# A change to a kernel

A Trainium2 kernel in Tile. Each change is traced through the code before it is run; then its result is given, and at the end why.

## The inputs

From the reference program:

~~~python
D_MODEL = 1024
BATCH = 1
SEQ = 512
DEPTH = 2
A_GROUPS = 8
A_GROUP_DIM = 64
A_WIDTH = A_GROUPS * A_GROUP_DIM
A_CHUNK = 128
B_HEADS = 8
B_HEAD_DIM = 64
B_WIDTH = B_HEADS * B_HEAD_DIM
B_BRANCHES = ((128, 1), (512, 4), (2048, 16))
B_BLOCK = 128
C_HEADS = 4
C_DK = 128
C_DV = 256
C_GATE_RANK = 16
C_TAU = 16.0
C_CHUNK = 64
D_FF = 2816
CONV_W = 3
EPS = 1e-6
NEG = -1e30
N_EVEN = (DEPTH + 1) // 2
N_ODD = DEPTH // 2
EVEN_IN = 2 * A_WIDTH + 3 * B_WIDTH
ODD_IN = 2 * C_HEADS * C_DK + 2 * C_HEADS * C_DV + C_GATE_RANK
N_HEADS_ATTN = 8
HEAD_DIM = 64
N_KV_GROUPS = 2
HEADS_PER_GROUP = N_HEADS_ATTN // N_KV_GROUPS
D_ATTN = N_HEADS_ATTN * HEAD_DIM
D_KV = N_KV_GROUPS * HEAD_DIM
D_CONV = D_MODEL - D_ATTN
CONV_WIDTH = 3
CMP_BLOCK = 32
CMP_STRIDE = 16
CMP_OVERLAP = CMP_BLOCK // CMP_STRIDE
CMP_HIDDEN = 256
SEL_BLOCK = 64
SEL_RATIO = SEL_BLOCK // CMP_STRIDE
N_SELECT = 16
WINDOW = 512
Q_BLOCK = 128
ROPE_THETA = 500000.0
ROPE_DIM = HEAD_DIM // 4
NEG_INF = -1e30
def setup_inputs(seed=0):
    out = dict(first_inputs(seed))
    for name, value in second_inputs(seed + 1).items():
        if name != "x":
            out[name + "_2"] = value
    return out
def setup_inputs(seed=0):
    import zlib
    import numpy as np
    out = dict(_drawn_inputs(seed))
    spreads = {}
    factors = {'ev_a_ln_b': 8.0,
     'ev_q_g': 5.195,
     'ev_k_g': 4.489,
     'ffn_conv_b': 4.357,
     'cmp_pe_k_2': 8.0,
     'cmp_pe_v_2': 2.941,
     'ffn2_norm_post_2': 2.714}
    for name, (base, spread) in spreads.items():
        noise = np.random.default_rng([zlib.crc32(name.encode()), seed]).standard_normal(out[name].shape)
        drawn = base * np.exp(spread * noise) if base else spread * noise
        out[name] = __import__('jax').numpy.asarray(drawn.astype(out[name].dtype))
    for name, factor in factors.items():
        out[name] = (out[name] * factor).astype(out[name].dtype)
    return out
~~~

## The kernel

This version passes the check below. Parts that the changes do not touch are left out, as marked.

~~~python
from contextlib import ExitStack
import heapq
import math
import concourse.bass as bass
import concourse.tile as tile
from concourse import mybir
F32 = mybir.dt.float32
F32R = mybir.dt.float32r
I32 = mybir.dt.int32
AF = mybir.ActivationFunctionType
ALU = mybir.AluOpType
AX = mybir.AxisListType
S = 512
D = 1024
NT = 4
KB = 8
FF = 2816
FB = 22
EPS = 1e-6
def rows(ap, n):
    return bass.AP(tensor=ap.tensor, offset=ap.offset, ap=[[0, 128], [1, n]])
HALF = [slice(0, 512), slice(512, 1024)]
def tok(t):
    return slice(t * 128, t * 128 + 128)
class Core:
    def __init__(self, ctx, tc):
        self.tc, self.nc = tc, tc.nc
        pool = lambda name, **k: ctx.enter_context(tc.tile_pool(name=name, **k))
        self.const = pool("const", bufs=1)
        self.res = pool("res", bufs=1)
        self.arena = pool("arena", bufs=1)
        self.wraw = pool("wraw", bufs=2)
        self.wsp = pool("wsp", bufs=11)
        self.tmp = pool("tmp", bufs=2)
        self.tiny = pool("tiny", bufs=3)
        self.diag = pool("diag", bufs=3)
        self.psum = pool("psum", bufs=8, space=bass.MemoryType.PSUM)
        self.mhalf = self.const.tile([128, 1], F32, name="mhalf")
        self.nc.vector.memset(self.mhalf, -0.5)
        self.x = [self.res.tile([128, D], F32, name=f"x{t}") for t in range(NT)]
        self.clk, self.seq, self.queue, self.inside = 0.0, 0, [], False
    def after(self, us, fn, tag=None):
        self.seq += 1
        heapq.heappush(self.queue, (self.clk + us, self.seq, tag, fn))
    def pop(self):
        fn = heapq.heappop(self.queue)[3]
        was, self.inside = self.inside, True
        fn()
        self.inside = was
    def tick(self):
        while not self.inside and self.queue and self.queue[0][0] <= self.clk:
            self.pop()
    def ensure(self, tag):
        while any(e[2] == tag for e in self.queue):
            self.pop()
    def flush(self):
        while self.queue:
            self.pop()
    def mm(self, out, a, b, start, stop, us=None, loose=False):
        r = self.nc.tensor.matmul(out, a, b, start=start, stop=stop, skip_group_check=loose)
        n = 1
        for d in b.shape[1:]:
            n *= d
        self.clk += us if us is not None else max(n, 128) * 0.42e-3
        self.tick()
        return r
    def tr(self, out, src):
        self.clk += 0.213
        self.nc.tensor.transpose(out, src, self.ident)
        self.tick()
    def mm3(self, out, a, b, start, stop):
        self.mm(out, a[0], b[0], start, False)
        self.mm(out, a[0], b[1], False, False)
        return self.mm(out, a[1], b[0], False, stop)
    def bank(self, shape=(128, 512)):
        return self.psum.tile(list(shape), F32, name="ps")
    def big(self, shape, dtype=F32, name="big"):
        return self.arena.tile(list(shape), dtype, name=name, tag="big", bufs=4)
    def mid(self, shape, dtype=F32, name="mid"):
        return self.arena.tile(list(shape), dtype, name=name, tag="mid", bufs=7)
    def small(self, n, name="sm"):
        return self.arena.tile([128, n], F32, name=name, tag="sm", bufs=1)
    def load(self, ap, shape):
        raw = self.wraw.tile(list(shape), F32, name="raw")
        self.nc.sync.dma_start(raw, ap)
        return raw
    def split_to(self, hi, lo, src):
        self.nc.scalar.copy(hi, src)
        self.nc.vector.tensor_sub(lo, src, hi.bitcast(F32))
    def piece(self, src):
        hi = self.wsp.tile(list(src.shape), F32R, name="wh")
        lo = self.wsp.tile(list(src.shape), F32R, name="wl")
        self.split_to(hi, lo, src)
        return hi, lo
    def rstd(self, ss, n, w, k=1.0):
        nc = self.nc
        r = self.tiny.tile([128, w], F32, name="rstd")
        nc.vector.tensor_scalar(r, ss, 1.0 / (n * k * k), EPS / (k * k), op0=ALU.mult, op1=ALU.add)
        nc.gpsimd.tensor_tensor(r, r, self.mhalf.to_broadcast([128, w]), op=ALU.pow)
        return r
    def new_xt(self):
        self.xh = self.big([128, KB, S], F32R, "xth")
        self.xl = self.big([128, KB, S], F32R, "xtl")
    def put_x(self, t, b, ps):
        dst = (slice(None), slice(4 * b, 4 * b + 4), tok(t))
        self.split_to(self.xh[dst], self.xl[dst], ps)
    def inv(self, ss, eps):
        nc = self.nc
        m = self.tiny.tile([128, 1], F32, name="rstd")
        nc.vector.tensor_scalar(m, ss[:, 0:1], ss[:, 1:2], eps, op0=ALU.add, op1=ALU.add)
        nc.gpsimd.tensor_tensor(m, m, self.mhalf, op=ALU.pow)
        return m
    def norm_in(self, t, g, wait, put, acc=None):
        nc = self.nc
        x = self.x[t]
        acc = acc or [self.bank() for _ in range(2)]
        xp = self.tmp.tile([128, D], F32, name="xn")
        ss = self.tiny.tile([128, 2], F32, name="ss2")
# ... lines 119 to 123 left out
        dg = self.diag.tile([128, 128], F32, name="dg")
        self.normed = nc.vector.tensor_scalar(dg, self.ident, r, None, op0=ALU.mult).ins
        def pe():
            for b in range(2):
                ps = self.bank((128, 4, 128))
                for j in range(4):
                    self.mm(ps[:, j], xp[:, tok(4 * b + j)], dg, True, True, us=0.213)
                put(t, b, ps)
        self.after(wait, pe, ("xt", t))
    def new_forms(self):
        self.sums = []
        self.raw4 = self.big([128, 4, 4, 256], F32, "raw4")
        self.forms = {}
        for n in ("11", "12", "22", "s1", "s2", "s3", "s4"):
            f = self.mid([128, 2, 4, 256], F32R, "f" + n)
            self.forms[n] = f[:, 0], f[:, 1]
    def put_forms(self, t, b, ps):
# ... lines 141 to 143 left out
        def form(n, src):
            self.split_to(self.forms[n][0][:, :, c], self.forms[n][1][:, :, c], src)
# ... lines 146 to 151 left out
        else:
            a21 = self.a21
            form("22", ps)
            def sums():
                nc.vector.tensor_add(q[2], ps, q[2])
                form("s1", q[2])
                nc.vector.tensor_sub(q[3], q[2], q[0])
                form("s2", q[3])
                nc.vector.tensor_sub(q[0], q[0], a21)
                form("s3", q[0])
                nc.gpsimd.tensor_sub(q[1], q[1], q[3])
                form("s4", q[1])
            self.sums.append(sums)
    def need_x(self, *ts):
        for t in ts:
            self.ensure(("xt", t))
    def outproj(self, wd, n, part, late, finish, order=None):
        acc = [[self.bank() for _ in range(2)] for _ in range(NT)]
        hs, ws, raw = [], [], None
        def step(t, k):
            for b in range(2):
                self.mm3(acc[t][b], (hs[k][0][:, tok(t)], hs[k][1][:, tok(t)]), ws[k][b], k == 0, k == n - 1)
        for k in range(n):
            f = order[k] if order else k
            if k % 2 == 0:
                raw = self.load(wd[f * 128:f * 128 + 256].rearrange("(k p) c -> p k c", p=128), (128, 2, D))
            ws.append([self.piece(raw[:, k % 2, HALF[b]]) for b in range(2)])
            hs.append(part(f))
            if k < n - late:
                for t in range(NT):
                    step(t, k)
        finish.start()
        for t in range(NT):
            for k in range(n - late, n):
                step(t, k)
            finish(t, acc[t])
    def proj_tok(self, w, c0, n, evac, tok_outer=False):
        ws = []
        for q in range(2):
            raw = self.load(w[q * 512:q * 512 + 512, c0:c0 + n].rearrange("(k p) c -> p k c", p=128), (128, 4, n))
            ws += [self.piece(raw[:, r]) for r in range(4)]
        def step(ps, t, k):
            self.mm3(ps[:, :n], (self.xh[:, k, tok(t)], self.xl[:, k, tok(t)]), ws[k], k == 0, k == KB - 1)
        if tok_outer:
            for t in range(NT):
                self.need_x(t)
                ps = self.bank()
                for k in range(KB):
                    step(ps, t, k)
                    yield
                evac(t, ps)
        else:
            self.need_x(*range(NT))
            ps = [self.bank() for _ in range(NT)]
            for k in range(KB):
                for t in range(NT):
                    step(ps[t], t, k)
                    yield
            for t in range(NT):
                evac(t, ps[t])
    def proj_feat(self, w, c0, n, evac):
        self.need_x(*range(NT))
        raw = self.load(w[:, c0:c0 + n].rearrange("(k p) c -> p k c", p=128), (128, KB, n))
        w2 = [self.piece(raw[:, 4 * q:4 * q + 4]) for q in range(2)]
        ps = self.bank()
        for k in range(KB):
            self.mm3(ps[:n], [w[:, k % 4] for w in w2[k // 4]], (self.xh[:, k], self.xl[:, k]), k == 0, k == KB - 1)
            yield
        evac(ps)
    def ffn(self, wg, wu, wd, finish, conv=None, late=4):
        nc, tc = self.nc, self.tc
        h3 = [self.big([128, 8, S], F32, f"h{j}") for j in range(3)]
        gr = self.big([128, 4, 2, S], F32, "gr")
        if conv is not None:
            cw = self.small(4 * FB).rearrange("p (j f) -> p j f", j=4)
            nc.sync.dma_start(cw, conv)
        X = self.forms
        def hp(p):
            return h3[p // 4][:, 2 * (p % 4):2 * (p % 4) + 2]
        def weights(w, p):
            raw = self.load(w[:, p * 256:p * 256 + 256].rearrange("(k p) c -> p k c", p=128), (128, KB, 256))
# ... lines 233 to 238 left out
            nc.gpsimd.tensor_sub(b21, b11, b21)
            def rest():
                for i, src in ((6, b11), (7, b12), (3, b22)):
                    r[i] = self.piece(src)
            return r, b21, rest
        def prod(bank, c0, form, w, start):
            f = X[form]
            out = bank[:, c0:c0 + 256]
            for k in range(4):
                a, b = (w[0][:, k], w[1][:, k]), (f[0][:, k], f[1][:, k])
                self.mm(out, a[0], b[0], start and k == 0, False, loose=True)
                self.mm(out, a[0], b[1], False, False, loose=True)
                self.mm(out, a[1], b[0], False, k == 3, loose=True)
        todo = [(w, n, p) for p in range(FB // 2) for n, w in ((0, wg), (1, wu))]
        live, ahead = {}, 2
        def quad(d, j, e):
            return d[:, j].rearrange("p (a e c) -> p a e c", a=2, e=2)[:, :, e]
        def half(bank, e):
            return bank[:, 256 * e:256 * e + 256].rearrange("p (a c) -> p a c", a=2)
        def first(m):
            w, n, p = todo[m]
            r, b21, rest = weights(w, p)
            s = live[m] = Unit(w=r, b21=b21, rest=rest, a=self.bank(), c=self.bank())
            s.d = hp(p) if n else gr[:, p % 4]
            s.q = [[quad(s.d, j, e) for j in range(2)] for e in range(2)]
            prod(s.a, 0, "11", r[1], True)
            nc.scalar.copy(s.q[0][0], half(s.a, 0))
            prod(s.c, 0, "12", r[2], True)
            nc.vector.tensor_add(s.q[0][0], half(s.c, 0), s.q[0][0])
        def second(m):
            s = live[m]
            s.w[4] = self.piece(s.b21)
            prod(s.c, 256, "22", s.w[4], True)
        def middle(m):
            s = live[m]
            s.rest()
            s.b = self.bank()
            prod(s.b, 0, "s1", s.w[5], True)
# ... lines 277 to 284 left out
        def last(m):
# ... lines 286 to 294 left out
            else:
                c = self.tmp.tile([128, 2, S], F32, name="xn")
                for j in range(2):
                    f = 2 * p + j
                    nc.scalar.activation(c[:, j], g[:, j], AF.Identity, bias=cw[:, 3, f:f + 1], scale=cw[:, 2, f:f + 1])
                    for e in (1, 2):
                        nc.vector.scalar_tensor_tensor(c[:, j, e:], g[:, j, :S - e], cw[:, 2 - e, f:f + 1], c[:, j, e:],
                                                       op0=ALU.mult, op1=ALU.add)
                nc.scalar.activation(g, c, AF.Silu)
# ... lines 304 to 321 left out
        def part(f):
            q = jit[f // 2 % 2][:, f % 2]
            self.split_to(q[:, 0], q[:, 1], h3[f // 8][:, f % 8])
            return q[:, 0], q[:, 1]
        self.outproj(wd, FB, part, late, finish)
    def stack_q(self, q2, t, pt):
        nc = self.nc
        for e in range(2):
            src = pt[e * 64:e * 64 + 64]
            nc.scalar.copy(q2[0:64, e::2, tok(t)], src)
            nc.vector.tensor_sub(q2[64:128, e::2, tok(t)], src, q2[0:64, e::2, tok(t)].bitcast(F32))
    def attend(self, units, mask8, srings, prings, depth=3, fill=None, share=0.0):
        nc = self.nc
        ns, np_ = len(srings), len(prings)
        def scores(m, u):
            n = max(256, (u.i + 1) * 128)
            ps = self.bank()
            self.mm(ps[:, :n], u.q, u.kh[:, :n], True, False)
            self.mm(ps[:, :n], u.q, u.kl[:, :n], False, True)
            s = srings[m % ns]
            nm = self.tiny.tile([128, 1], F32, name="nm")
            den = self.tiny.tile([128, 1], F32, name="den")
# ... lines 344 to 347 left out
            rec = self.tiny.tile([128, 1], F32, name="rec")
            nc.vector.reciprocal(rec, den)
            dg = self.diag.tile([128, 128], F32, name="dg")
            if u.gate is None:
                nc.gpsimd.tensor_scalar(dg, self.ident, rec, None, op0=ALU.mult)
            else:
                nc.gpsimd.tensor_scalar(dg, self.ident, rec, u.gate, op0=ALU.mult, op1=ALU.mult)
            return lambda: probs(m, u, s, dg)
        def probs(m, u, s, dg):
            pt = self.bank()
            for j in range(u.i + 1):
                self.mm(pt[:, tok(j)], s[:, tok(j)], dg, True, True, us=0.213)
            hi, lo = prings[m % np_]
            n = (u.i + 1) * 128
            self.split_to(hi[:, :n], lo[:, :n], pt[:, :n])
            return lambda: values(u, hi, lo)
        def values(u, hi, lo):
            po = u.out()
            dst = po.tile[:64, tok(u.i)]
            with ExitStack() as st:
                if po.last is not None:
                    st.enter_context(self.tc.issue_after(po.last.ins))
                for j in range(u.i + 1):
# ... lines 371 to 373 left out
                    po.last = self.mm(dst, vl, hi[:, tok(j)], False, u.stop and j == u.i, us=0.056)
            if u.done is not None:
                u.done()
        s1, s2 = [], []
        def turn():
            if s1:
                s2.append(s1.pop(0)())
            if len(s2) > 1 or not s1:
                s2.pop(0)()
            if fill is not None:
                fill(share)
        for m, u in enumerate(units):
            if u.before is not None:
                u.before()
            s1.append(scores(m, u))
            if len(s1) >= depth:
                turn()
        while s1 or s2:
            turn()
class Finish:
    def __init__(self, k, post=None, scale=1.0, pre=None, out=None, forms=False):
        self.k, self.post, self.scale, self.pre, self.out, self.forms = k, post, scale, pre, out, forms
        self.fresh, self.mix = True, None
    def start(self):
        self.buf = self.k.big([128, 2, D], F32, "gains")
        for e, g in enumerate((self.post, self.pre)):
            if g is not None:
                self.k.nc.sync.dma_start(self.buf[:, e], rows(g, D))
    def __call__(self, t, acc):
        k, nc = self.k, self.k.nc
        x = k.x[t]
        if self.mix is not None:
            yc, rs = self.mix
            for b in range(2):
# ... lines 408 to 412 left out
        else:
            post = self.buf[:, 0]
            sq = k.tmp.tile([128, D], F32, name="xn")
            ss = k.tiny.tile([128, 2], F32, name="ss2")
# ... lines 417 to 422 left out
            for b in range(2):
                nc.vector.scalar_tensor_tensor(x[:, HALF[b]], acc[b], r, x[:, HALF[b]], op0=ALU.mult, op1=ALU.add)
                if self.out is not None:
                    nc.sync.dma_start(self.out[tok(t), HALF[b]], x[:, HALF[b]])
        if self.out is None:
            if self.fresh:
                (k.new_forms if self.forms else k.new_xt)()
                self.fresh = False
            k.norm_in(t, self.buf[:, 1], 6 if self.post is not None else 4,
                      k.put_forms if self.forms else k.put_x, acc)
class Bank:
    def __init__(self, tile):
        self.tile, self.last = tile, None
class Unit:
    def __init__(self, **k):
        self.gate = self.done = self.before = None
        self.start = self.stop = True
        self.__dict__.update(k)
def go(gen):
    for _ in gen:
        pass
def even_mixer(k, p, late, finish):
# ... lines 445 to 460 left out
    aT = k.mid([128, NT, 512], F32, "aT")
    go(k.proj_tok(p["w_in"], 0, 512, lambda t, ps: nc.scalar.activation(ug[:, t], ps, AF.Gelu), tok_outer=True))
    def ev_v(t, ps):
        g = k.tmp.tile([128, 512], F32, name="xn")
        nc.scalar.activation(g, ps, AF.Gelu)
        st = k.tiny.tile([128, 6], F32, name="st")
        mv = k.tiny.tile([128, 2], F32, name="mv")
        nc.vector.bn_stats(st, g)
        nc.vector.bn_aggr(mv, st)
        r = k.rstd(mv[:, 1:2], 1.0, 1)
        nc.vector.tensor_scalar(g, g, mv[:, 0:1], r, op0=ALU.subtract, op1=ALU.mult)
        nc.vector.tensor_mul(g, g, lg)
        nc.vector.tensor_add(g, g, lb)
        k.split_to(vnh[:, t], vnl[:, t], g)
    go(k.proj_tok(p["w_in"], 512, 512, ev_v, tok_outer=True))
    wsr = k.load(p["wsT"], (128, 8, 128))
    nc.vector.tensor_mul(wsr, wsr, low.unsqueeze(1).to_broadcast([128, 8, 128]))
    ws = [k.piece(wsr[:, 4 * q:4 * q + 4]) for q in range(2)]
    def chunk(f):
# ... lines 480 to 486 left out
        def pe():
            pt = k.bank()
            for t in range(NT):
                k.tr(pt[:, tok(t)], ug[:, t, tok(f)])
            nc.scalar.copy(aT[:, f], pt)
        k.after(3, pe, "a")
    for f in range(4):
        k.after(8 + 3 * f, lambda f=f: chunk(f), "a")
    q2 = k.big([128, 8, S], F32R, "q2")
    kn = k.mid([128, NT, 8, 64], F32, "kn")
    def qk_norm(ps, g, dst):
        p3 = ps.rearrange("p (h c) -> p h c", h=8)
        sq = k.tmp.tile([128, 512], F32, name="xn")
        nc.scalar.activation(sq, ps, AF.Square)
        ss = k.tiny.tile([128, 8], F32, name="ss8")
        nc.vector.reduce_sum(ss, sq.rearrange("p (h c) -> p h c", h=8), axis=AX.X)
        r = k.rstd(ss, 64, 8)
        nc.vector.tensor_mul(dst, p3, r.unsqueeze(2).to_broadcast([128, 8, 64]))
        nc.vector.tensor_mul(dst, dst, g.unsqueeze(1).to_broadcast([128, 8, 64]))
    def ev_q(t, ps):
        qn = k.tmp.tile([128, 8, 64], F32, name="xn")
        qk_norm(ps, gq, qn)
        def pe():
            pt = k.bank((128, 4, 128))
            for j in range(4):
                k.tr(pt[:, j], qn[:, 2 * j:2 * j + 2])
            k.stack_q(q2, t, pt)
        k.after(4, pe, "q")
    go(k.proj_tok(p["w_in"], 1024, 512, ev_q))
    go(k.proj_tok(p["w_in"], 1536, 512, lambda t, ps: qk_norm(ps, gk, kn[:, t])))
    vhl = k.big([128, 2, NT, 512], F32R, "vhl")
    vh, vl = vhl[:, 0], vhl[:, 1]
    go(k.proj_tok(p["w_in"], 2048, 512, lambda t, ps: k.split_to(vh[:, t], vl[:, t], ps)))
    k.flush()
    oT = k.mid([128, NT, 512], F32, "oT")
    khr = k.mid([128, NT, S], F32R, "khr")
    klr = k.mid([128, NT, S], F32R, "klr")
    srb = k.big([128, KB, S], F32, "srb")
    prb = k.big([128, KB, S], F32R, "prb")
    def keys(h):
        kd = k.tmp.tile([128, NT, 2, 64], F32, name="xn")
        nc.gpsimd.tensor_copy(kd, kn[:, :, h].unsqueeze(2).to_broadcast([128, NT, 2, 64]))
        def pe():
            pk = k.bank()
            for t in range(NT):
                k.tr(pk[:, tok(t)], kd[:, t])
            k.split_to(khr[:, h % 4], klr[:, h % 4], pk)
        return pe
    units, kf = [], {}
    for h in range(8):
        po = Bank(None)
        def out(po=po):
            if po.tile is None:
                po.tile = k.bank()
            return po
        def done(po=po, h=h):
            b = (h % 2) * 64
            nc.scalar.copy(oT[b:b + 64, h // 2], po.tile[:64])
        for i in range(NT):
            u = Unit(q=q2[:, h, tok(i)], kh=khr[:, h % 4], kl=klr[:, h % 4], i=i, out=out,
                     v=lambda j, h=h: (vh[:, j, h * 64:h * 64 + 64], vl[:, j, h * 64:h * 64 + 64]))
            if i == 3:
                u.done = done
            if i == 0 and h < 7:
                u.before = lambda h=h: kf.update({h + 1: keys(h + 1)})
            if i == 2 and h < 7:
                u.before = lambda h=h: kf[h + 1]()
            units.append(u)
    keys(0)()
    k.attend(units, mask8, [srb[:, j] for j in range(8)], [(prb[:, j], prb[:, 4 + j]) for j in range(4)])
    hs = k.big([128, 8, S], F32R, "hs")
    def part(f):
        hh, hl = hs[:, f % 4], hs[:, 4 + f % 4]
        k.split_to(hh, hl, aT[:, f] if f < 4 else oT[:, f - 4])
        return hh, hl
    k.outproj(p["w_out"], 8, part, late, finish)
def gla_mixer(k, p, late, finish):
    nc, tc = k.nc, k.tc
    SC = 128 ** -0.5
    v = k.big([128, NT, D], F32, "v")
    wa = k.tmp.tile([16, 512], F32, name="xn")
    nc.sync.dma_start(wa, p["w_a2"])
    sm = k.small(4 + 16)
    bat = sm[:, 0:4]
    dec = sm[:, 4:20].rearrange("p (h t) -> p h t", h=4)
    nc.sync.dma_start(bat, p["ba"])
    def ev_v(t, ps, c):
        nc.scalar.copy(v[:, t, c:c + 512], ps)
    go(k.proj_tok(p["w_in"], 1024, 512, lambda t, ps: ev_v(t, ps, 0), tok_outer=True))
    b = k.mid([128, 4, S], F32, "b")
    la = k.mid([128, 4, S], F32, "la")
    ga = k.tmp.tile([16, S], F32, name="xn")
    def ev_ga(ps):
        nc.scalar.copy(ga, ps[:16])
        k.after(2, log_a, "ga")
    def log_a():
        pre = []
# ... lines 584 to 591 left out
        for h in range(4):
            for t in range(NT):
                nc.vector.tensor_tensor_scan(b[:, h, tok(t)], k.ones.to_broadcast([128, 128]), la[:, h, tok(t)], 0.0,
                                             op0=ALU.mult, op1=ALU.add)
    go(k.proj_feat(p["w_in"], 3072, 16, ev_ga))
    go(k.proj_tok(p["w_in"], 1536, 512, lambda t, ps: ev_v(t, ps, 512)))
    k.ensure("ga")
    qt = k.mid([128, 4, S], F32, "qt")
    kt = k.mid([128, 4, S], F32, "kt")
# ... lines 601 to 604 left out
    def exps(h):
        bh = b[:, h].rearrange("p (t c) -> p t c", t=NT)
        d = k.tmp.tile([128, NT, 128], F32, name="xn")
        d2 = k.tmp.tile([128, NT, 128], F32, name="xn")
# ... lines 609 to 615 left out
        nc.gpsimd.tensor_copy(dec[:, h], bh[:, :, 127])
        return d, d2, f, bh
    def ev_q(ps, h):
        d, d2, f, bh = e[h]
        p3 = ps.rearrange("p (t c) -> p t c", t=NT)
        q3 = qt[:, h].rearrange("p (t c) -> p t c", t=NT)
        nc.vector.scalar_tensor_tensor(q3, p3, SC, d, op0=ALU.mult, op1=ALU.mult)
        nc.vector.scalar_tensor_tensor(bh, p3, SC, bh, op0=ALU.mult, op1=ALU.mult)
        k.split_to(qsh[:, h], qsl[:, h], b[:, h])
    def ev_k(ps, h):
        d, d2, f, bh = e[h]
        p3 = ps.rearrange("p (t c) -> p t c", t=NT)
        nc.vector.tensor_mul(kt[:, h].rearrange("p (t c) -> p t c", t=NT), p3, d2)
        nc.vector.tensor_mul(ks[:, h].rearrange("p (t c) -> p t c", t=NT), p3, f)
    for h in range(4):
        e[h] = exps(h)
        go(k.proj_feat(p["w_in"], tok(h).start, 128, lambda ps: ev_q(ps, h)))
        go(k.proj_feat(p["w_in"], 512 + tok(h).start, 128, lambda ps: ev_k(ps, h)))
    rr = k.big([128, 2, NT, 512], F32, "r")
    r = [rr[:, c] for c in range(2)]
    for c in range(2):
        go(k.proj_tok(p["w_in"], 2048 + 512 * c, 512, lambda t, ps: nc.scalar.activation(r[c][:, t], ps, AF.Silu)))
    k.flush()
    H = k.big([128, KB * S], F32R, "H")
    L = k.big([128, KB * S], F32R, "L")
# ... lines 641 to 643 left out
    nc.sync.dma_start(low, p["low"])
    cut = lambda c, n: (H[:, c:c + n], L[:, c:c + n])
    def scores(t):
        ps = k.bank((128, 4, 128))
        for h in range(4):
            k.mm(ps[:, h], kt[:, h, tok(t)], qt[:, h, tok(t)], True, True, us=0.22)
        am = k.tmp.tile([128, 4, 128], F32, name="xn")
        nc.gpsimd.memset(am, 0.0)
        nc.vector.copy_predicated(am, low.bitcast(I32).unsqueeze(1).to_broadcast([128, 4, 128]), ps)
        k.split_to(*[a.rearrange("p (h c) -> p h c", h=4) for a in cut(3072 + 512 * (t % 2), 512)], am)
    def keys(t):
        ps = k.bank()
        for h in range(4):
            k.tr(ps[:, tok(h)], ks[:, h, tok(t)])
        k.split_to(*cut(1024 + 512 * (t % 2), 512), ps)
    def vals(t):
        k.split_to(*cut(0, 1024), v[:, t])
    def update(t):
        for g in range(2):
            ps = k.bank((128, 2, 256))
            for h in (2 * g, 2 * g + 1):
                c = 1024 + 512 * (t % 2) + 128 * h
                k.mm3(ps[:, h - 2 * g], cut(c, 128), cut(256 * h, 256), True, True)
                if t == 0:
                    nc.vector.tensor_copy(st[:, h], ps[:, h - 2 * g])
                else:
                    nc.vector.scalar_tensor_tensor(st[:, h], st[:, h], dec[:, h, t:t + 1], ps[:, h - 2 * g],
                                                   op0=ALU.mult, op1=ALU.add)
    def outs(t):
        for g in range(2):
# ... lines 674 to 680 left out
            y = k.tmp.tile([128, 2, 256], F32, name="xn")
            ss = k.tiny.tile([128, 2], F32, name="ss2")
# ... lines 683 to 691 left out
    def turn(t):
        if not out:
            oh = k.big([128, KB, S], F32R, "oh")
            out["h"] = [oh[:, 0:4], oh[:, 4:8]]
            out["l"] = k.big([128, KB, S], F32R, "ol")
        for g in range(2):
            ps = k.bank((128, 4, 128))
            for j in range(4):
                k.tr(ps[:, j], r[g][:, t, tok(j)])
            k.split_to(out["h"][g][:, :, tok(t)], out["l"][:, 4 * g:4 * g + 4, tok(t)], ps)
# ... lines 702 to 704 left out
    for t in range(NT):
# ... lines 706 to 714 left out
        if t == NT - 1:
            for j in range(NT):
                turn(j)
    k.outproj(p["w_out"], 8, lambda f: (out["h"][f // 4][:, f % 4], out["l"][:, f]), late, finish)
NCMP = 31
def rope_tables(k, pos, inv_freq):
    nc = k.nc
    c16 = k.const.tile([128, NT, 16], F32, name="c16")
    s16 = k.const.tile([128, NT, 16], F32, name="s16")
    pi = k.tmp.tile([128, NT], I32, name="xn")
# ... lines 725 to 730 left out
    nc.vector.tensor_mul(ang, pf.unsqueeze(2).to_broadcast([128, NT, 8]), fr.unsqueeze(1).to_broadcast([128, NT, 8]))
    big = 1.5 * 2.0 ** 23
    nc.vector.tensor_scalar(q, ang, 1.0 / (2 * math.pi), None, op0=ALU.mult)
    nc.vector.tensor_scalar(q, q, big, None, op0=ALU.add)
    nc.vector.tensor_scalar(q, q, -big, None, op0=ALU.add)
    rest, part = 2 * math.pi, ang
    for bits in (5, 13, 21, None):
        c = rest if bits is None else math.floor(rest * 2.0 ** bits) / 2.0 ** bits
        rest -= c
        nc.vector.scalar_tensor_tensor(r, q, -c, part, op0=ALU.mult, op1=ALU.add)
        part = r
    lim = 3.1415925
    nc.vector.tensor_scalar(r, r, -lim, lim, op0=ALU.max, op1=ALU.min)
    nc.scalar.activation(s16[:, :, 8:16], r, AF.Sin)
    nc.vector.tensor_scalar(s16[:, :, 0:8], s16[:, :, 8:16], -1.0, None, op0=ALU.mult)
# ... lines 746 to 748 left out
    nc.vector.tensor_copy(c16[:, :, 8:16], c16[:, :, 0:8])
    return c16, s16
def hybrid_mixer(k, p, cs, late, finish):
    nc, tc = k.nc, k.tc
    w_in = p["w_in"]
    c16, s16 = cs
    cst = k.mid([128, 2048], F32, "cst")
    at = [0]
    def cell(*sh):
        n = math.prod(sh)
        c = cst[:, at[0]:at[0] + n]
        at[0] += n
        if len(sh) > 1:
            names = "abcd"[:len(sh)]
            c = c.rearrange(f"p ({' '.join(names)}) -> p {' '.join(names)}", **dict(zip(names, sh)))
        return c
    small = {}
    for n, sh in (("pe", (2, 16)), ("cw", (3, 4)), ("gn", (8,)), ("cm", (NT, NCMP)), ("rv", (1,)), ("causal", (640,))):
        small[n] = cell(*sh)
        nc.sync.dma_start(small[n], p[n])
    causal = small["causal"]
    w2k, w2v = cell(2, 2, 64), cell(2, 64)
    for e in range(2):
# ... lines 772 to 777 left out
    k2 = k.mid([128, 4, S], F32, "k2")
    kkt = k.big([128, 2, 4, S], F32R, "kk")
    vvt = k.mid([128, 2, NT, 2, 128], F32R, "vv")
    kk, vv = (kkt[:, 0], kkt[:, 1]), (vvt[:, 0], vvt[:, 1])
    misc = k.mid([128, 2048], F32, "misc")
    pc = misc[:, 0:1024].rearrange("p (g s) -> p g s", g=2)
    ring = [misc[:, 1024 + 256 * e:1280 + 256 * e] for e in range(4)]
    kds = [z.rearrange("p (g e c) -> p g e c", g=2, e=2) for z in ring]
    scs = [z.rearrange("p (h n) -> p h n", h=8) for z in ring]
    count = [0]
    def rope(x, t, nh):
        a, b = ra[:, :nh], rb[:, :nh]
        g = nc.gpsimd
        bc = lambda z, c0, c1: z[:, t, c0:c1].unsqueeze(1).to_broadcast([128, nh, c1 - c0])
        g.tensor_mul(a, x[:, :, 0:16], bc(c16, 0, 16))
        g.tensor_mul(b[:, :, 0:8], x[:, :, 8:16], bc(s16, 0, 8))
        g.tensor_mul(b[:, :, 8:16], x[:, :, 0:8], bc(s16, 8, 16))
        g.tensor_add(x[:, :, 0:16], a, b)
    def keys(t, src, kind):
        kd = kds[count[0] % 4]
        count[0] += 1
        nc.scalar.copy(kd, src.rearrange("p (g c) -> p g c", g=2).unsqueeze(2).to_broadcast([128, 2, 2, 64]))
        rope(kd.rearrange("p g e c -> p (g e) c"), t, 4)
        def pe():
            ps = k.bank((128, 4, 128))
            for g in range(2):
                k.tr(ps[:, g], kd[:, g])
            k.split_to(kk[0][:, 2 * kind:2 * kind + 2, tok(t)], kk[1][:, 2 * kind:2 * kind + 2, tok(t)],
                       ps[:, :2])
        k.after(3, pe, ("kk", t))
    def ev_b(t, ps):
        cd = k.tmp.tile([128, 4, 2, 64], F32, name="xn")
        nc.scalar.copy(cd, ps[:, 0:256].rearrange("p (g c) -> p g c", g=4).unsqueeze(2).to_broadcast([128, 4, 2, 64]))
        def pe():
            pk = k.bank((128, 4, 128))
            for c in range(4):
                k.tr(pk[:, c], cd[:, c])
            c0 = t * 128
            nc.scalar.copy(k2[0:64, :, c0:c0 + 128], pk[0:64])
            e = 1 if t == 0 else 0
            nc.vector.tensor_copy(k2[64:128, :, c0 + e - 1:c0 + 127], pk[64:128, :, e:])
        k.after(1.5, pe, "k2")
        keys(t, ps[:, 256:384], 0)
        k.split_to(vv[0][:, t, 0], vv[1][:, t, 0], ps[:, 384:512])
    go(k.proj_tok(w_in, 512, 512, ev_b, tok_outer=True))
    flat = {}
    def flats(kind):
        f = k.tmp.tile([128, 16, 2, NCMP], F32, name="xn")
        for g in range(2):
            for u in range(2):
                src = k2[:, 2 * kind + g, 16 * u:496 + 16 * u].rearrange("p (n l e) -> p l n e", n=NCMP, l=8)
                nc.vector.tensor_add(f[:, 8 * u:8 * u + 8, g], src[:, :, :, 0],
                                     small["pe"][:, kind, 8 * u:8 * u + 8].unsqueeze(2).to_broadcast([128, 8, NCMP]))
        dst = k.mid([128, 16, 2, 2 * NCMP], F32R, "flat")
        k.split_to(dst[:, :, 0], dst[:, :, 1], f.rearrange("p l g n -> p l (g n)"))
        flat[kind] = dst
    def flats2():
        k.ensure("k2")
        flats(0)
        flats(1)
    k.after(4, flats2, "fl")
    def ev_c(t, ps):
        keys(t, ps[:, 0:128], 1)
        k.split_to(vv[0][:, t, 1], vv[1][:, t, 1], ps[:, 128:256])
        nc.scalar.activation(gs[:, t], ps[:, 256:280], AF.Exp, scale=-1.0)
        nc.vector.tensor_scalar(gs[:, t], gs[:, t], 1.0, None, op0=ALU.add)
        nc.vector.reciprocal(gs[:, t], gs[:, t])
    go(k.proj_tok(w_in, 1024, 280, ev_c, tok_outer=True))
    def ev_a(t, ps):
        rq = k.tmp.tile([128, 8, 64], F32, name="xn")
        nc.scalar.copy(rq, ps.rearrange("p (h c) -> p h c", h=8))
        def raw():
            pt = k.bank((128, 4, 128))
            for j in range(4):
                k.tr(pt[:, j], rq[:, 2 * j:2 * j + 2])
            nc.scalar.copy(qr[:, :, tok(t)], pt)
            rope(rq, t, 8)
            k.after(3, turned, ("q", t))
        def turned():
            pt = k.bank((128, 4, 128))
            for j in range(4):
                k.tr(pt[:, j], rq[:, 2 * j:2 * j + 2])
            k.stack_q(q2, t, pt)
        k.after(1, raw, ("q", t))
    q2 = k.big([128, 8, S], F32R, "q2")
    qr = k.mid([128, 4, S], F32, "qr")
    go(k.proj_tok(w_in, 0, 512, ev_a, tok_outer=True))
    k.ensure("fl")
    nc.gpsimd.memset(kc, 0.0)
    def hidden(kind, w1):
        ps = k.bank()
        for q in range(2):
            raw = k.load(w1[q * 1024:q * 1024 + 1024].rearrange("(l p) c -> p l c", p=128), (128, 8, 256))
            for r in range(4):
                w = k.piece(raw[:, 2 * r:2 * r + 2])
                for l in range(2):
                    m = 8 * q + 2 * r + l
                    f = flat[kind][:, m].rearrange("p e c -> p (e c)")
                    k.mm(ps[:124, :256], f, w[0][:, l], m == 0, False)
                    k.mm(ps[:124, :256], f, w[1][:, l], False, m == 15)
                    yield
        h = k.tmp.tile([124, 256], F32, name="xn")
        nc.scalar.copy(h, ps[:124, :256])
        k.after(2, lambda: turned_h(kind, h), "pc")
    def turned_h(kind, h):
        ps = k.bank((128, 2, 2, 62))
        for c in range(2):
            k.clk += 0.21
            nc.tensor.transpose(ps[:, c].rearrange("p e n -> p (e n)"), h[:, tok(c)], k.ident[:124, :124])
        nc.scalar.copy(hk, ps[:, :, 0])
        nc.vector.tensor_add(hk, ps[:, :, 1], hk)
        v = nc.vector
        v.tensor_mul(hu, hk, hk)
        v.tensor_scalar(hu, hu, 0.044715, 1.0, op0=ALU.mult, op1=ALU.add)
        v.tensor_mul(hu, hu, hk)
        nc.scalar.activation(hu, hu, AF.Exp, scale=-2 * (2 / math.pi) ** 0.5)
        v.tensor_scalar(hu, hu, 1.0, None, op0=ALU.add)
        v.reciprocal(hu, hu)
        if kind == 0:
            v.tensor_mul(hk, hk, hu)
        else:
            hv = k.tmp.tile([128, 2, 2, 4, 32], F32, name="xn")
            nc.gpsimd.memset(hv, 0.0)
            for a in range(4):
                v.tensor_mul(hv[:, :, :, a, 0:NCMP], hk.rearrange("p c (g n) -> p c g n", g=2),
                             hu.rearrange("p c (g n) -> p c g n", g=2))
        k.after(7, comp_k if kind == 0 else lambda: comp_v(hv), "pc")
    def comp_k():
        ps = k.bank((128, 2, NCMP))
        for c in range(2):
            k.mm(ps, w2k[:, c], hk[:, c], c == 0, c == 1, us=0.21)
        nc.vector.tensor_copy(kc[0:64, :, 0:NCMP], ps[0:64])
        nc.scalar.copy(kc[64:128, :, NCMP:62], ps[64:128])
        for t in range(NT):
            k.after(2.5 + 2 * t, lambda t=t: comp_scores(t), "pc")
    def comp_v(hv):
        for g in range(2):
            ps = k.bank()
            for c in range(2):
                k.mm(ps[:, :64], hv[:, c, g], w2v[:, c], c == 0, c == 1, us=0.43)
            nc.vector.tensor_copy(vc[:, g], ps[:, :64])
    def comp_scores(t):
        ps = k.bank((128, 4, 128))
        for j in range(4):
            k.mm(ps[:, j, 0:62], qr[:, j, tok(t)], kc[:, j // 2], True, True, us=0.21)
        sc = scs[t]
        nc.gpsimd.memset(sc[:, :, NCMP:32], 0.0)
        s4 = sc.rearrange("p (j e) n -> p j e n", j=4)[:, :, :, 0:NCMP]
        nc.vector.tensor_add(s4, ps[:, :, 0:62].rearrange("p j (e n) -> p j e n", e=2),
                             small["cm"][:, t].unsqueeze(1).unsqueeze(1).to_broadcast([128, 4, 2, NCMP]))
        s3 = sc[:, :, 0:NCMP]
        mx = k.tiny.tile([128, 8], F32, name="mx")
        nc.vector.reduce_max(mx, s3, axis=AX.X)
        nc.vector.tensor_sub(s3, s3, mx.unsqueeze(2).to_broadcast([128, 8, NCMP]))
        nc.scalar.activation(s3, s3, AF.Exp, scale=0.125)
        den = k.tiny.tile([128, 8], F32, name="den8")
        nc.vector.reduce_sum(den, s3, axis=AX.X)
        nc.vector.reciprocal(den, den)
        nc.vector.tensor_mul(den, den, gs[:, t].rearrange("p (h b) -> p h b", b=3)[:, :, 0])
        if t == 0:
            nc.vector.tensor_scalar(den, den, small["rv"], None, op0=ALU.mult)
        nc.vector.tensor_mul(s3, s3, den.unsqueeze(2).to_broadcast([128, 8, NCMP]))
        def turn():
            ps = k.bank((128, 2, 128))
            for g in range(2):
                k.tr(ps[:, g], sc[:, 4 * g:4 * g + 4])
            nc.scalar.copy(pc[:, :, tok(t)], ps)
        k.after(6, turn, "pc")
    def others():
        yield from hidden(0, p["w1_k"])
        yield from hidden(1, p["w1_v"])
        yield from conv_steps(k, p, small["cw"], small["gn"], w_in)
    rest = others()
    def fill(us):
        end = k.clk + us
        while k.clk < end:
            if next(rest, 0) is None:
                continue
            break
    p["sq"] = misc[:, 1536:2048]
    oT = k.mid([128, 4, S], F32, "oT")
    oq = misc[:, 1024:1536]
    pr = k.mid([128, 4, S], F32R, "pr")
    sr = k.mid([128, 4, S], F32, "sr")
    units, dones = [], []
    for h in range(8):
        g, b = h // 4, (h % 2) * 64
        po = Bank(None)
        def out(po=po):
            if po.tile is None:
                po.tile = k.bank()
            return po
        def done(po=po, h=h, g=g, b=b):
            a = 32 * (h % 4)
            with tc.issue_after(po.last.ins):
                k.mm(po.tile[:64], vc[a:a + 32, g], pc[a:a + 32, g], False, True, us=0.86)
            nc.scalar.copy(oT[b:b + 64, h // 2], po.tile[:64])
            if h % 2:
                squares(k, oq, oT[:, h // 2], h == 1)
        def both(last=done, h=h):
            dones.append(last)
            if h % 2:
                k.ensure("pc")
                while dones:
                    dones.pop(0)()
        for i in range(NT):
            for kind in range(2):
                u = Unit(q=q2[:, h, tok(i)], kh=kk[0][:, 2 * kind + g], kl=kk[1][:, 2 * kind + g], i=i, out=out,
                         gate=gs[:, i, 3 * h + 1 + kind:3 * h + 2 + kind], start=False, stop=False,
                         v=lambda j, kind=kind, g=g: tuple(z[:, j, kind, g * 64:g * 64 + 64] for z in vv))
                if i == 0 and kind == 0:
                    u.start = True
                if h == 0 and kind == 0:
                    u.before = lambda i=i: (k.ensure(("q", i)), k.ensure(("kk", i)))
                if i == NT - 1 and kind == 1:
                    u.done = both
                units.append(u)
    k.attend(units, causal, [sr[:, j] for j in range(4)], [(pr[:, 2 * j], pr[:, 2 * j + 1]) for j in range(2)],
             fill=fill, share=1.2)
    go(rest)
    k.flush()
    hs = k.big([128, 4, 2, S], F32R, "hs")
    ss = k.bank()
    for t in range(NT):
        k.mm(ss[:, t:t + 1], oq[:, tok(t)], k.ones, True, True, us=0.06)
    finish.mix = p["yc"], k.rstd(ss[:, 0:NT], 512, NT)
    def part(f):
        gained(k, hs[:, f], oT[:, f], small["gn"][:, f:f + 1])
        return hs[:, f, 0], hs[:, f, 1]
    k.outproj(p["w_out"], 4, part, late, finish)
def gained(k, dst, src, g):
    k.nc.scalar.activation(dst[:, 0], src, AF.Copy, scale=g)
    k.nc.vector.scalar_tensor_tensor(dst[:, 1], src, g, dst[:, 0].bitcast(F32), op0=ALU.mult, op1=ALU.subtract)
def squares(k, acc, src, first):
    if first:
        k.nc.scalar.activation(acc, src, AF.Square)
    else:
        sq = k.tmp.tile([128, S], F32, name="xn")
        k.nc.scalar.activation(sq, src, AF.Square)
        k.nc.gpsimd.tensor_add(acc, acc, sq)
def conv_steps(k, p, cw, gn, w_in):
    nc = k.nc
    cv = k.mid([128, 4, S], F32, "cv")
    for f in range(4):
        keep = {}
        def ev(ps, n):
            keep[n] = ps
        yield from k.proj_feat(w_in, 1816 + 128 * f, 128, lambda ps: ev(ps, "c"))
        u = k.tmp.tile([128, S], F32, name="xn")
        nc.scalar.copy(u, keep["c"])
        yield from k.proj_feat(w_in, 2328 + 128 * f, 128, lambda ps: ev(ps, "x"))
        nc.vector.tensor_mul(u, keep["x"], u)
        y = cv[:, f]
        nc.scalar.activation(y, u, AF.Copy, scale=cw[:, 2, f:f + 1])
        for j in (1, 2):
            nc.vector.scalar_tensor_tensor(y[:, j:], u[:, :S - j], cw[:, 2 - j, f:f + 1], y[:, j:],
                                           op0=ALU.mult, op1=ALU.add)
        yield from k.proj_feat(w_in, 1304 + 128 * f, 128, lambda ps: ev(ps, "b"))
        nc.vector.tensor_mul(y, keep["b"], y)
        for e in ((), (0, 1), (2,), (3,))[f]:
            squares(k, p["sq"], cv[:, e], e == 0)
    yc = p["yc"] = k.big([128, NT, D], F32, "yc")
    hc = k.big([128, 4, 2, S], F32R, "hc")
    ws, rs = [], []
    for e in range(2):
        raw = k.load(p["w_out"][512 + 256 * e:768 + 256 * e].rearrange("(k p) c -> p k c", p=128), (128, 2, D))
        ws += [[k.piece(raw[:, j, HALF[b]]) for b in range(2)] for j in range(2)]
    for f in range(4):
        gained(k, hc[:, f], cv[:, f], gn[:, 4 + f:5 + f])
    def norm():
        ss = k.bank()
        for t in range(NT):
            k.mm(ss[:, t:t + 1], p["sq"][:, tok(t)], k.ones, True, True, us=0.06)
        rs.append(k.rstd(ss[:, 0:NT], 512, NT))
    k.after(3, norm, "cn")
    for t in range(NT):
        for b in range(2):
            ps = k.bank()
            for f in range(4):
                k.mm3(ps, (hc[:, f, 0, tok(t)], hc[:, f, 1, tok(t)]), ws[f][b], f == 0, f == 3)
                yield
            k.ensure("cn")
            nc.scalar.activation(yc[:, t, HALF[b]], ps, AF.Copy, scale=rs[0][:, t:t + 1])
LATE = 4
DEPTH = 2
FFN_N = ("w_gate", "w_up", "w_down")
def program(tc, a, out):
    with ExitStack() as ctx:
# ... lines 1066 to 1069 left out
        k.ident = k.const.tile([128, 128], F32, name="ident")
        nc.sync.dma_start(k.ident, a["ident"])
        k.ones = k.const.tile([128, 1], F32, name="ones")
# ... lines 1073 to 1078 left out
        for l in range(DEPTH):
            fin = Finish(k, pre=a["norm_ffn_g"][l], forms=True)
            if l % 2 == 0:
                p = {n: a["ev_" + n] for n in ("w_in", "ln_g", "ln_b", "wsT", "bsT", "q_g", "k_g", "w_out")}
                p.update(mask8=a["mask8"], low=a["low"])
                even_mixer(k, p, LATE, fin)
            else:
                p = {n: a["od_" + n] for n in ("w_in", "w_a2", "ba", "head_g", "w_out")}
                p.update(low=a["low"])
                gla_mixer(k, p, LATE, fin)
# ... lines 1089 to 1091 left out
        for l in range(DEPTH):
            k.ffn(*[a[f"ffn1_{n}_2"][l] for n in FFN_N],
                  Finish(k, post=a["ffn1_norm_post_2"][l], scale=0.5, pre=a["mix_norm_pre_2"][l]), late=LATE)
            p = {n: a[m][l] for n, m in (("w_in", "w_in_2"), ("w1_k", "cmp_w1_k_2"), ("w2_k", "cmp_w2_k_2"),
                                         ("w1_v", "cmp_w1_v_2"), ("w2_v", "cmp_w2_v_2"), ("w_out", "w_out_2"),
                                         ("pe", "pe_2"), ("cw", "cw_2"), ("gn", "gn_2"))}
            p.update(cm=a["cm"], rv=a["rv"], causal=a["causal"])
            hybrid_mixer(k, p, cs, LATE,
# ... lines 1100 to 1105 left out
def arrays(i):
    import numpy as np
    i = {n: np.asarray(v) for n, v in i.items()}
    a = {n: i[n] for n in ("norm_mix_g", "norm_ffn_g", "ffn_w_gate", "ffn_w_up", "ffn_w_down", "positions_2",
# ... lines 1110 to 1113 left out
    a["x"] = i["x"][0]
    for n, m in (("w_in", "w_in"), ("ln_g", "a_ln_g"), ("ln_b", "a_ln_b"), ("q_g", "q_g"), ("k_g", "k_g"),
                 ("w_out", "w_out")):
        a["ev_" + n] = i["ev_" + m][0]
    a["ev_wsT"] = i["ev_a_ws"][0].transpose(2, 0, 1)
    a["ev_bsT"] = i["ev_a_bs"][0].T
    for n in ("w_in", "w_a2", "head_g", "w_out"):
        a["od_" + n] = i["od_" + n][0]
    a["od_ba"] = i["od_b_a"][0].reshape(4, 128).T
# ... lines 1123 to 1139 left out
    a["inv_freq"] = np.float32(500000.0) ** (-np.arange(8, dtype=np.float32) * np.float32(2.0) / np.float32(16))
    return {n: np.ascontiguousarray(v) for n, v in a.items()}
def kernel(**inputs):
    import concourse.bacc as _bacc
    from concourse.bass_utils import run_bass_kernel_spmd as _run
    nc = _bacc.Bacc("TRN2", target_bir_lowering=False, num_devices=1)
    feed, a = {}, {}
    for n, v in arrays(inputs).items():
        feed[f"in_{n}_dram"] = v
        a[n] = nc.dram_tensor(f"in_{n}_dram", v.shape, mybir.dt.from_np(v.dtype), kind="ExternalInput").ap()
    out = nc.dram_tensor("out_0_dram", (1, S, D), F32, kind="ExternalOutput").ap()
    with tile.TileContext(nc, schedule_with_timeline_sim=True) as tc:
        program(tc, a, out[0])
    r = _run(nc, [feed], core_ids=[0])
    return r.results[0]["out_0_dram"]
~~~

## The check

Each version is built for the chip and then run in the instruction-level simulator with its race detector on. The run must end, and the outputs must be finite and agree with the reference within bounds. A version can fail by a data race, a semaphore race, a deadlock, NaN or inf, wrong values, a read of memory that it has not written, or a refusal by the build. The simulator fills memory that was never written with NaN and refuses most reads of bytes that still belong to an earlier tile. Tile gives a tile its slot at its first write; tiles of one tag take their slots in the order in which the code first writes them, while other ready work may be reordered; a deadlock over slots is found when the kernel is built.

## Change 1, to the kernel above

~~~diff
--- before.py
+++ after.py
@@ -1,6 +1,7 @@
 from contextlib import ExitStack
 import heapq
 import math
+from itertools import chain
 import concourse.bass as bass
 import concourse.tile as tile
 from concourse import mybir
@@ -859,10 +860,6 @@
                 k.tr(pt[:, j], rq[:, 2 * j:2 * j + 2])
             k.stack_q(q2, t, pt)
         k.after(1, raw, ("q", t))
-    q2 = k.big([128, 8, S], F32R, "q2")
-    qr = k.mid([128, 4, S], F32, "qr")
-    go(k.proj_tok(w_in, 0, 512, ev_a, tok_outer=True))
-    k.ensure("fl")
     nc.gpsimd.memset(kc, 0.0)
     def hidden(kind, w1):
         ps = k.bank()
@@ -902,14 +899,20 @@
                 v.tensor_mul(hv[:, :, :, a, 0:NCMP], hk.rearrange("p c (g n) -> p c g n", g=2),
                              hu.rearrange("p c (g n) -> p c g n", g=2))
         k.after(7, comp_k if kind == 0 else lambda: comp_v(hv), "pc")
+    comp_done = []
     def comp_k():
         ps = k.bank((128, 2, NCMP))
         for c in range(2):
             k.mm(ps, w2k[:, c], hk[:, c], c == 0, c == 1, us=0.21)
         nc.vector.tensor_copy(kc[0:64, :, 0:NCMP], ps[0:64])
         nc.scalar.copy(kc[64:128, :, NCMP:62], ps[64:128])
+        comp_done.append(0)
+    def comp_all():
+        if not comp_done:
+            k.after(2, comp_all, "pc")
+            return
         for t in range(NT):
-            k.after(2.5 + 2 * t, lambda t=t: comp_scores(t), "pc")
+            k.after(2 * t, lambda t=t: comp_scores(t), "pc")
     def comp_v(hv):
         for g in range(2):
             ps = k.bank()
@@ -917,6 +920,7 @@
                 k.mm(ps[:, :64], hv[:, c, g], w2v[:, c], c == 0, c == 1, us=0.43)
             nc.vector.tensor_copy(vc[:, g], ps[:, :64])
     def comp_scores(t):
+        k.ensure(("q", t))
         ps = k.bank((128, 4, 128))
         for j in range(4):
             k.mm(ps[:, j, 0:62], qr[:, j, tok(t)], kc[:, j // 2], True, True, us=0.21)
@@ -943,11 +947,17 @@
                 k.tr(ps[:, g], sc[:, 4 * g:4 * g + 4])
             nc.scalar.copy(pc[:, :, tok(t)], ps)
         k.after(6, turn, "pc")
-    def others():
-        yield from hidden(0, p["w1_k"])
-        yield from hidden(1, p["w1_v"])
-        yield from conv_steps(k, p, small["cw"], small["gn"], w_in)
-    rest = others()
+    q2 = k.big([128, 8, S], F32R, "q2")
+    qr = k.mid([128, 4, S], F32, "qr")
+    comp = iter(())
+    for n, _ in enumerate(k.proj_tok(w_in, 0, 512, ev_a, tok_outer=True)):
+        if n == 8:
+            k.ensure("fl")
+            comp = chain(hidden(0, p["w1_k"]), hidden(1, p["w1_v"]))
+        next(comp, 0), next(comp, 0)
+    go(comp)
+    k.after(2.5, comp_all, "pc")
+    rest = conv_steps(k, p, small["cw"], small["gn"], w_in)
     def fill(us):
         end = k.clk + us
         while k.clk < end:
@@ -988,7 +998,7 @@
                 if i == 0 and kind == 0:
                     u.start = True
                 if h == 0 and kind == 0:
-                    u.before = lambda i=i: (k.ensure(("q", i)), k.ensure(("kk", i)))
+                    u.before = lambda i=i: [k.ensure(z) for z in (("q", i), ("kk", i), ("kk", max(i, 1)))]
                 if i == NT - 1 and kind == 1:
                     u.done = both
                 units.append(u)
~~~

### Trace

1. The hunks, in order.
 - Hunk 1 imports `chain`.
 - Hunk 2 removes `q2`, `qr`, the q projection and `k.ensure("fl")` from above the memset of `kc`.
 - Hunk 3 makes `comp_k` append to `comp_done`. The scheduling of `comp_scores` moves to `comp_all`, which posts itself again while `comp_done` is empty.
 - Hunk 4 puts `k.ensure(("q", t))` in front of `comp_scores`.
 - Hunk 5 interleaves `hidden(0)` and `hidden(1)` with the q projection (tags `ps`, `wh`, `wl`, `raw`, `xn`), posts `comp_all` at 2.5, and leaves only `conv_steps` in `rest`.
 - Hunk 6 adds `("kk", max(i, 1))` to the waits of head 0.

2. Loop trips. `proj_tok` with `tok_outer=True` yields 4 × 8 = 32 times, n = 0..31. At n=7, t=0, k=7 has been issued. At n=8, `ev_a(0)` has run and t=1, k=0 has been issued. Each `hidden` yields 16 times and two `next` calls run per n, so `hidden(0)` fills n=8..15. Its tail (`h`, then `turned_h` posted) runs at n=16, and the tail of `hidden(1)` at n=24. Later `next(comp, 0)` calls return 0, and `go(comp)` meets an exhausted iterator. Both kinds therefore run in full. `flat[kind]` exists before use because of `k.ensure("fl")` at n==8.

3. Do the `wh` and `wl` slots (11 each) deadlock? The projection holds 8 pieces of [128,512] until its last token. `hidden` makes pieces of [128,2,256], the same 2 KiB, so 3 slots remain. Piece 3 needs piece 0 of `hidden` released, and its four matmuls are emitted before piece 3 is made. This works only if slots come from a free set. Under strict rotation, piece 3 would wait on `ws[0]` of the projection, whose last reader comes later. The `ps` tag settles this: `po.tile` stays live for a whole head while far more than 8 other banks pass through the same tag. A strict rotation could not carry that, so a held slot is skipped, and three free slots suffice.

4. `raw` (2 slots, 8 KiB each). The projection splits both raws before its first step. `hidden` loads [128,8,256], also 8 KiB, and each raw ends with its fourth piece. No raw waits on a later instruction.

5. PSUM. In the new phase the open banks are one projection `ps` and one `hidden` `ps`, plus transposes and the product of `comp_k`, which are emptied at once. `evac` reads the bank before the next token takes one. The two groups lie in different banks, so a `start=True` of one does not clear the other: the Trainium skill's PSUM page limits the clearing of written-bits to the bank that the output occupies. In `attend` the held banks are `po` of an even head, `po` of the odd head and one convolution bank, well under 8.

6. `xn` (2 slots). `rq` of token 1 is written just before the `h` of `hidden(0)` at n=16. The `rq` of token 0 was transposed the second time during t=1, since `raw` comes after 1 and `turned` after 3 more, against about 8.6 us for a token. At n=24, `rq` of token 2 and the `h` of kind 1 are live. `turned_h(1)` transposes `h` before `hv` is first written. `rq` of token 3 follows after `turned` of token 2. The `u` of `conv_steps` is first written after a whole `proj_feat`, about 5.2 us of filling, when `comp_v` has been emitted. No reader that frees an `xn` tile depends on a blocked one.

7. `hk` and `hu` are shared by both kinds. Could `turned_h(1)` overwrite `hk` before `comp_k` reads it? Tile keeps emission order between accesses that conflict, as those to `hk` do, so the clock decides. Let T0 be the end of `hidden(0)`. `turned_h(0)` comes at about T0+2, adds 0.42, and posts `comp_k` at +7, so about T0+9.4 to T0+9.8. From T0 to the end of `hidden(1)` there are 8 trips of 0.645 (`mm3` over 512 columns) plus 0.43 (four matmuls over 256), which is 8.6. The transposes of `raw` and `turned` for token 1 add about 1.7, and `turned_h(0)` adds 0.42. `turned_h(1)` is therefore due near T0+12.7. The heap pops `comp_k` first by about 3 us.

8. Does `comp_all` spin? Inside `ensure`, a re-post at `clk + 2` with the clock at rest could be popped for ever ahead of a later `comp_k`. That requires `comp_done` to be empty. The projection ends after T0+15, while `comp_k` runs near T0+9.8, and `comp_all` is due 2.5 after the end. `comp_done` is filled by then, so the re-post branch is not taken.

9. `comp_scores(t)` reads `qr[:, j, tok(t)]`, written by `raw`. The new `k.ensure(("q", t))` also covers the re-posted `turned`, because both carry the same tag. `ensure` may run inside a popped function: it calls `pop` directly and restores `inside`. `kc` is zeroed before `comp_k` writes its two diagonal parts, and `kc[64:128, :, NCMP:62]` still lands after the memset.

10. `misc` aliasing. `scs[t]` is the same bytes as `kds`. The last `keys` transpose carries `("kk", 3)`, posted at 3 from `ev_c(3)`, so it is emitted during token 0 of the q projection, long before the first `comp_scores`. `p["sq"]` is `misc[:, 1536:2048]`, which is `ring[2]` and `ring[3]`, and `conv_steps` now starts earlier. Its first write there is `squares(..., True)` at f=1, after six `proj_feat` calls of 5.16, about 31 us. The `turn` of token 3 is due near 2.5 + 6 + 6 = 14.5 plus small terms. The write to `sq` follows the transposes. `oq` is first written in `done` of head 1, behind `k.ensure("pc")`.

11. `mid` (7 slots). The flats end before `attend`, leaving `cst`, `vv`, `misc`, `qr`, then `sr`, `pr`, `cv`: seven. `oT` is the eighth. It is first written after `k.ensure("pc")`, by which point every `comp_scores` reader of `qr` has been emitted. Those readers need neither `oT` nor `cv`, so `qr` is released. `k2` ended with `flats`.

12. `big` (4 slots): `xh`, `xl`, `kk`, `q2`. `yc` and `hc` take the slots of `xh` and `xl` after the last `proj_feat`, which precedes their first write in the generator. That order is unchanged.

13. Hunk 6. `scores` reads `u.kh[:, :n]` with n = max(256, ...), so i=0 touches token 1. The added tag orders that read after the write. All `kk` events are posted by then, and waiting on an absent tag returns at once.

14. The definitions of `kc`, `hk`, `ra` and `rb` are partly left out (lines 772 to 777), so an overlap of `kc` with a rope buffer cannot be tested. No printed line suggests one.

15. Forecast: the version should pass. The riskiest new access is the reuse of `hk` by `turned_h(1)`. It is closed by `k.after(7, comp_k ...)` falling about 3 us ahead in the heap. Next is slot pressure on `wh` and `wl`, closed by the three slots left free and the earlier-emitted readers. The remaining doubt lies in the scheduler's slot handling and the unseen lines.

Verdict before the run: it passes the check (chance of passing: 83 in 100).

### Result

The version passed the check.

## Why change 1 passed

A near version read memory that it had not written, or went out of bounds:

~~~text
RuntimeError: Attempt to read data for sbuf tensor qr_16102 (id: 2071) accessed memory that's potentially conflicting with
  - jit_14735 (line 81, 
~~~

From that version to this one:

~~~diff
--- before.py
+++ after.py
@@ -900,4 +900,5 @@
                              hu.rearrange("p c (g n) -> p c g n", g=2))
         k.after(7, comp_k if kind == 0 else lambda: comp_v(hv), "pc")
+    comp_done = []
     def comp_k():
         ps = k.bank((128, 2, NCMP))
@@ -906,6 +907,11 @@
         nc.vector.tensor_copy(kc[0:64, :, 0:NCMP], ps[0:64])
         nc.scalar.copy(kc[64:128, :, NCMP:62], ps[64:128])
+        comp_done.append(0)
+    def comp_all():
+        if not comp_done:
+            k.after(2, comp_all, "pc")
+            return
         for t in range(NT):
-            k.after(2.5 + 2 * t, lambda t=t: comp_scores(t), "pc")
+            k.after(2 * t, lambda t=t: comp_scores(t), "pc")
     def comp_v(hv):
         for g in range(2):
@@ -915,4 +921,5 @@
             nc.vector.tensor_copy(vc[:, g], ps[:, :64])
     def comp_scores(t):
+        k.ensure(("q", t))
         ps = k.bank((128, 4, 128))
         for j in range(4):
@@ -950,4 +957,5 @@
         next(comp, 0), next(comp, 0)
     go(comp)
+    k.after(2.5, comp_all, "pc")
     rest = conv_steps(k, p, small["cw"], small["gn"], w_in)
     def fill(us):
~~~

The easiest place to break is `comp_scores(t)`, which reads `qr[:, j, tok(t)]`. Those columns are written by `raw`, which `ev_a(t)` posts one unit later. `comp_k` now runs inside the q projection, at about T0+9.8, where T0 is the end of `hidden(0)` (n=16).

The near version posted `comp_scores` from `comp_k` at `2.5 + 2 * t`, with no wait on the `("q", t)` tag. That puts token 3 due near T0+18.3, while the projection ends near T0+18 even before the added score matmuls, and `raw(3)` is posted one unit after that. The read was then emitted before its writer, so Tile had no write to order it after. The message fits: `qr_16102` is read on bytes that may still belong to `jit_14735`. It does not name the token; 3 is likely.

Here `k.after(2.5, comp_all, "pc")` stands after the projection, behind the last `raw` at 1. `k.ensure(("q", t))` pops any remaining producer whatever the clock says. The deciding rule comes from the code and the message: emission order decides which write a read sees, and a first read before the first write meets the earlier tile's bytes. The kernel before the change finished the projection before `hidden` started, so `comp_scores` came later still.

The trace in hindsight. The forecast was right. Step 9 decided it, with step 8 placing `comp_all` after the projection. The recount agrees: 32 trips, 8 × (0.645 + 0.43) = 8.6, `comp_k` at about T0+9.8 against `turned_h(1)` near T0+12.7, six projections giving about 31. Step 8 gives both times, but the trace did not draw from them that `comp_k` itself now precedes the last `raw`, which is why `comp_scores` can no longer be posted from `comp_k`. Step 3 inferred free-set slot handling, and step 14 rested on left-out lines; the pass settles both for build and simulator, not for the chip.

To carry over. When queued callbacks are interleaved with the loop that posts their producers, check for each callback that every slice it reads has its writer emitted first, for example by posting after the loop or by a tag wait once the producer is posted (waiting on an absent tag returns at once), and not by a clock estimate alone.
